# Transformer block with gated convolution and attention branches and a feed-forward

A Trainium2 kernel in Tile, and a series of changes to it. Each change is traced through the code, then its result is given.

The kernel runs one block: a normalised projection, a gated convolution branch, sixteen attention heads, gates that merge the branches, an output projection and a feed-forward layer. Most matmul operands go through `split`, where ScalarE writes a high part in F32R and VectorE the remainder; `product` accumulates high-high, high-low and low-high terms in PSUM. Many weights pass through the tags `raw`, `whi` and `wlo` of pool `wp`, four slots each, many reloaded activations through `raw` alone, and larger intermediates are stored in DRAM tiles. For the gate pairs, `token_forms` and `sums` build block sums of activations and weights, and the tiles from `quarter` carry the partial results to `dgate`. Inside `manual_schedule` the Activation, DVE and PE instructions keep the order of the code, while tracked dependencies make each instruction wait for its data and each first write wait for a free slot.

## The inputs

The reference program's inputs, by name, type and shape:

~~~text
x: float32 [1, 1024, 1024]
norm1_g: float32 [1, 1024]
w_in: float32 [1, 1024, 7168]
gate_b: float32 [1, 2048]
conv_w: float32 [1, 31, 1024]
conv_b: float32 [1, 1024]
conv_norm_g: float32 [1, 1024]
w_conv_out: float32 [1, 1024, 1024]
q_norm_g: float32 [1, 64]
k_norm_g: float32 [1, 64]
w_attn_out: float32 [1, 1024, 1024]
w_out: float32 [1, 1024, 1024]
norm2_g: float32 [1, 1024]
w_up: float32 [1, 1024, 5632]
ffn_conv_w: float32 [1, 3, 5632]
ffn_conv_b: float32 [1, 5632]
w_down: float32 [1, 2816, 1024]
~~~

## The kernel

This version passes the check below. Parts that the changes do not touch are left out, as marked.

~~~python
from collections import deque
from contextlib import ExitStack
import numpy as np
import concourse.bass as bass
import concourse.bacc as bacc
import concourse.tile as tile
from concourse import mybir
from concourse.bass_utils import run_bass_kernel_spmd
from concourse.masks import make_identity
from concourse._compat import with_exitstack
F32 = mybir.dt.float32
F32R = mybir.dt.float32r
AF = mybir.ActivationFunctionType
ALU = mybir.AluOpType
AX = mybir.AxisListType
PSUM = bass.MemoryType.PSUM
DRAM = bass.MemoryType.DRAM
P = 128
D = 1024
T = 1024
KT = D // P
H = 16
DH = 64
DFF = 2816
FT = DFF // P
CW = 31
FW = 3
EPS = 1e-6
LAG = 2
WARM = 7
FILL = (0.8, 2.2, 0.6, 0.6, 0.4, 1.7, 0.8, 0.9)
FIRST = 1.0
BACK = 5
SHARE = 0.6
PLAIN = (10, 11)
LATE = (12, 13, 14, 15)
PAIRS = ((0, 1), (2, 3), (4, 5), (6, 7), (8, 9))
COVER = 15
C_CW = 0
C_CB = C_CW + KT * CW
C_CG = C_CB + KT
C_GB = C_CG + KT
C_FW = C_GB + 2 * KT
C_FB = C_FW + 2 * FT * FW
C_QG = C_FB + 2 * FT
C_KG = C_QG + 1
C_N = C_KG + 1
@with_exitstack
def block_kernel(ctx: ExitStack, tc: tile.TileContext, x, xT, x0, g2, pack, mask,
                 w_first, w_ch, w_qkv, w_co, w_ao, w_o, w_up, w_down, out):
    nc = tc.nc
    act, dve, pool, pe, sp = nc.scalar, nc.vector, nc.gpsimd, nc.tensor, nc.sync
    cst = ctx.enter_context(tc.tile_pool(name="cst", bufs=1))
    wp = ctx.enter_context(tc.tile_pool(name="wp", bufs=1))
    psA = ctx.enter_context(tc.tile_pool(name="psA", bufs=2, space=PSUM))
    psB = ctx.enter_context(tc.tile_pool(name="psB", bufs=4, space=PSUM))
    dr = ctx.enter_context(tc.tile_pool(name="dr", bufs=1, space=DRAM))
    def big_ps(name):
        return psA.tile([P, T], F32, tag="A", name=name)
    def bank_ps(name):
        return psB.tile([P, 512], F32, tag="B", name=name)
    pk = cst.tile([P, C_N], F32, name="pk")
    ident = cst.tile([P, P], F32, name="ident")
    ones = cst.tile([P, P], F32, name="ones")
    mhalf = cst.tile([P, 8], F32, name="mhalf")
    qkg = cst.tile([P, 1], F32, name="qkg")
    def split(hi, lo, src):
        act.activation(hi, src, AF.Copy)
        dve.tensor_tensor(out=lo, in0=src, in1=hi.bitcast(F32), op=ALU.subtract)
    def stage(src, name):
        raw = wp.tile([P, 1024], F32, tag="raw", bufs=4, name=f"raw_{name}")
        sp.dma_start(raw.rearrange("p (a b) -> p a b", a=src.shape[1]) if len(src.shape) == 3 else raw, src)
        return raw
    def wsplit(src, name):
        hi = wp.tile([P, 1024], F32R, tag="whi", bufs=4, name=f"hi_{name}")[:, : src.shape[1]]
        lo = wp.tile([P, 1024], F32R, tag="wlo", bufs=4, name=f"lo_{name}")[:, : src.shape[1]]
        split(hi, lo, src)
        return hi, lo
    def wpiece(src, name, raw=None):
        raw = stage(src, name) if raw is None else raw
        hi, lo = wsplit(raw, name)
        if len(src.shape) == 3:
            hi = hi.rearrange("p (a b) -> p a b", a=src.shape[1])
            lo = lo.rearrange("p (a b) -> p a b", a=src.shape[1])
        return hi, lo
    def rstd_of(dst, ssq, n, tmp):
        dve.tensor_scalar(tmp, ssq, 1.0 / n, EPS, op0=ALU.mult, op1=ALU.add)
        pool.tensor_tensor(out=dst, in0=tmp, in1=mhalf[:, : tmp.shape[1]], op=ALU.pow)
# ... lines 89 to 96 left out
    def gemm_ch(ps, w, actT):
        for half in range(2):
            for _ in gemm_half(ps[:, half * 512 : half * 512 + 512], w, actT, half):
                pass
# ... lines 101 to 109 left out
    def product(o, wh, wl, bh, bl, start):
        for k in range(4):
            pe.matmul(o, wh[:, k, :], bh[:, k, :], start=(start and k == 0), stop=False, skip_group_check=not start)
            pe.matmul(o, wh[:, k, :], bl[:, k, :], start=False, stop=False, skip_group_check=not start)
            end = pe.matmul(o, wl[:, k, :], bh[:, k, :], start=False, stop=(k == 3), skip_group_check=not start)
        return end
    four = lambda t: t.rearrange("p (a b) -> p a b", b=P)
    def spill(dst, src):
        sp.dma_start(dst.bitcast(F32), src.bitcast(F32))
    def fetch(dst, src):
        sp.dma_start(dst.bitcast(F32), src.bitcast(F32))
    dq = [[dr.tile([P, 4, T], F32R, name=f"dq{i}_{a}") for a in range(2)] for i in range(2)]
    dk = [[dr.tile([P, 4, T], F32R, name=f"dk{i}_{a}") for a in range(2)] for i in range(2)]
    dv = [dr.tile([P, 8, 8, P], F32R, name=f"dv{i}") for i in range(2)]
    dh = dr.tile([P, KT, T], F32, name="dh")
    db12 = [dr.tile([P, 4, 512], F32R, name=f"db12_{i}") for i in range(2)]
    dgate = [dr.tile([P, T], F32, name=f"dgate{i}") for i in range(16)]
    da = dr.tile([P, KT, T], F32, name="da")
    dya = [dr.tile([P, T], F32, name=f"dya{i}") for i in range(8)]
    do_ = [dr.tile([P, KT, T], F32, name=f"do{i}") for i in range(2)]
    dff = [dr.tile([P, T], F32, name=f"dff{i}") for i in range(FT)]
    dx2 = [dr.tile([P, D], F32, name=f"dx2_{i}") for i in range(8)]
    dform = [[dr.tile([P, 1024], F32R, name=f"dform{f}_{i}") for i in range(7)] for f in range(3)]
    HALVES = (slice(0, 512), slice(512, 1024))
# ... lines 134 to 136 left out
    def ask_piece(hi, lo, src):
        pieces.append((hi, lo, src, count[2]))
        count[0] += 1
    half_done, highs = [], []
    def piece_low():
        while half_done:
            hi, lo, src = half_done.pop(0)
            dve.tensor_tensor(out=lo, in0=src, in1=hi.bitcast(F32), op=ALU.subtract)
            count[1] += 1
    def piece_high(age=0):
        if pieces and count[2] - pieces[0][3] >= age:
            hi, lo, src, _ = pieces.popleft()
            highs.append(act.activation(hi, src, AF.Copy))
            half_done.append((hi, lo, src))
    def one_piece():
        piece_low()
        piece_high()
        piece_low()
    def side_steps(hT, da, firsts, seconds):
        aT = []
        uses = []
        def ask_weights(src, name):
            raw = stage(src, name)
            hi = wp.tile([P, 1024], F32R, tag="whi", bufs=4, name=f"hi_{name}")
            lo = wp.tile([P, 1024], F32R, tag="wlo", bufs=4, name=f"lo_{name}")
# ... lines 162 to 164 left out
        def ask_conv(half, k):
            raw = stage(da[:, k : k + 2, half * 512 : half * 512 + 512], f"a{half}{k}")
            for i, c in enumerate(HALVES):
                ask_piece(aT[0][half][:, k + i, :], aT[1][half][:, k + i, :], raw[:, c])
            marks[half] = count[0]
        def gate(c, half):
            def go(w):
# ... lines 172 to 182 left out
                sg = cst.tile([P, 512], F32, tag="f2", bufs=2, name=f"gs_{c}_{half}")
# ... lines 184 to 187 left out
        def conv_out(c, half):
            def go(w):
# ... lines 190 to 196 left out
                ya = cst.tile([P, 512], F32, tag="f2", bufs=2, name=f"ya_{c}_{half}")
# ... lines 198 to 216 left out
        for i, (_, n, go) in enumerate(uses):
# ... lines 218 to 228 left out
            yield from go(w)
    def load_split(dst, src, half, name, ks=range(0, KT, 2)):
        for k in ks:
            raw = stage(src[:, k : k + 2, half * 512 : half * 512 + 512], f"{name}{half}{k}")
            split(dst[0][half][:, k : k + 2, :], dst[1][half][:, k : k + 2, :],
                  raw.rearrange("p (a b) -> p a b", a=2))
    edge = ctx.enter_context(tc.tile_pool(name="edge", bufs=1, side="right"))
    edge.tile([P, 248], F32, name="edge")
    hb1_cm = tc.tile_pool(name="hb1", bufs=1, side="right", reuse_waits="tile")
    hb1 = hb1_cm.__enter__()
    def hb_tiles(pl, name):
        t = [[pl.tile([P, KT, 512], F32R, tag=f"hb{a}{h}", name=f"{name}{a}{h}") for a in range(2)]
             for h in range(2)]
        return [[t[h][a] for h in range(2)] for a in range(2)]
    p1a_cm = tc.tile_pool(name="ph1a", bufs=1, side="right")
    p1a = p1a_cm.__enter__()
    p1_cm = tc.tile_pool(name="ph1", bufs=1)
    p1 = p1_cm.__enter__()
    if True:
        t4 = lambda name, dt=F32: p1a.tile([P, 1024], dt, tag="t4", bufs=4, name=name)
        g1c = p1.tile([P, KT], F32, name="g1c")
        bias2 = p1.tile([P, KT], F32, name="bias2")
        xt_ = [[p1.tile([P, CW - 1 + T], F32, tag="apad", bufs=10, name=f"xT{half}_{i}") for i in range(4)]
# ... lines 252 to 257 left out
        raw0 = [wp.tile([P, 1024], F32, tag="raw", bufs=4, name=f"raw_gv{n}") for n in range(4)]
        def first_weights(k):
            for i, c in enumerate(sides(k)):
                sp.dma_start(of_piece(raw0, k)[:, c],
                             w_first[k].rearrange("p c -> (p c)").rearrange("(i p c) -> i p c", i=len(sides(k)), p=P)[i])
# ... lines 263 to 269 left out
        def natural(tt):
            xn[tt] = t4(f"xn_{tt}") if tt > 1 else p1.tile([P, CW - 1 + T], F32, tag="apad", bufs=10, name=f"xn_{tt}")[:, 0:T]
            return sp.dma_start(xn[tt], x[tt * P : (tt + 1) * P, :])
# ... lines 273 to 283 left out
        st1 = p1.tile([P, 2, 8], F32, name="st1")
        fr = p1.tile([P, 8], F32R, name="fr")
        ones_r = p1.tile([P, P], F32R, name="ones_r")
        def squares(tt):
            act.activation(xn[tt], xn[tt], AF.Square, accum_out=st1[:, 0, tt : tt + 1])
        def factors(half):
            c = slice(half * 4, half * 4 + 4)
            rstd_of(st1[:, 1, c], st1[:, 0, c], D, st1[:, 0, c])
        def spread(half):
            ps = bank_ps(f"psr_{half}")
            for i, dg in enumerate(dgs[half]):
                pe.matmul(ps, ones_r, dg, start=(i == 0), stop=(i == 1))
            return ps
        dgs = {}
        def diagonals(half):
            c = slice(4 * half, 4 * half + 4)
            dgs[half] = [p1.tile([P, 527], F32R, tag="csum", bufs=1, name=f"dg_{half}")[:, 0:512],
                         p1.tile([P, T], F32R, tag="sqacc", bufs=1, name=f"dgl_{half}")[:, 0:512]]
            def diagonal(out, f):
                dve.tensor_tensor(out=out.rearrange("p (a b) -> p a b", a=4), in0=ident.unsqueeze(1).to_broadcast([P, 4, P]),
                                  in1=f.unsqueeze(2).to_broadcast([P, 4, P]), op=ALU.mult)
# ... lines 305 to 309 left out
        def high(half, k, scale=None):
            kw = {} if scale is None else {"scale": scale}
            act.activation(hT[0][half][:, k, :], xk(half, k), AF.Copy, **kw)
        def raw_high(k):
            if k:
                high(0, k, g1c[:, k : k + 1])
            else:
                dve.tensor_scalar(hT[0][0][:, 0, :], xk(0, 0), xt_[0][0][:, 0:1], 1.0, op0=ALU.mult, op1=ALU.mult)
        def raw_low(k):
            dve.scalar_tensor_tensor(out=hT[1][0][:, k, :], in0=xk(0, k), scalar=g1c[:, k : k + 1],
                                     in1=hT[0][0][:, k, :].bitcast(F32), op0=ALU.mult, op1=ALU.subtract)
        def normed(half, k):
            dve.scalar_tensor_tensor(out=xk(half, k), in0=xk(half, k), scalar=g1c[:, k : k + 1],
                                     in1=rows[half], op0=ALU.mult, op1=ALU.mult)
        def low(half, k):
            return dve.tensor_tensor(out=hT[1][half][:, k, :], in0=xk(half, k), in1=hT[0][half][:, k, :].bitcast(F32),
                              op=ALU.subtract)
        wfirst = [[wp.tile([P, 1024], F32R, tag=t, bufs=4, name=f"{t}_gv{n}") for n in range(4)] for t in ("whi", "wlo")]
# ... lines 328 to 332 left out
        glu0 = {}
        def pair(c, half, ks, passes, which):
            o = glu0[c, half][which]
            at = slice((2 * c + which) * P, (2 * c + which + 1) * P)
# ... lines 337 to 342 left out
        def padded(c):
            a = p1.tile([P, CW - 1 + T], F32, tag="apad", bufs=10, name=f"apad_{c}")
            apad.append(a.rearrange("p (s m) -> p s m", s=2))
            pool.memset(apad[c][:, :, 0:15], 0.0)
# ... lines 347 to 366 left out
        ENG = mybir.EngineType
        HH, HL, LH = ((0, 0),), ((0, 1),), ((1, 0),)
        a, b = range(4), range(4, 8)
        with tc.manual_schedule(engines={ENG.Activation, ENG.DVE, ENG.PE}):
# ... lines 371 to 416 left out
            rows[0] = p1.tile([P, T], F32, tag="sqacc", bufs=1, name="rb")[:, 0:512]
# ... lines 418 to 457 left out
        sqacc = p1.tile([P, T], F32, tag="sqacc", bufs=1, name="sqacc")
        taps = pk[:, C_CW : C_CW + KT * CW].rearrange("p (c j) -> p c j", c=KT)
        both = p1.tile([P, KT, 16], F32, name="both")
        def conv_branch():
            dve.tensor_copy(both[:, :, 0:1], taps[:, :, 0:1])
            dve.tensor_tensor(out=both[:, :, 1:16], in0=taps[:, :, 2:31:2], in1=taps[:, :, 1:30:2], op=ALU.add)
            dve.tensor_scalar(bias2, pk[:, C_CB : C_CB + KT], 2.0, None, op0=ALU.mult)
            accs = []
            for c in range(8):
                acc = p1.tile([P, CW - 1 + T], F32, tag="apad", bufs=10, name=f"cacc_{c}")[:, 0:T]
                e, s_ = acc[:, 0:512], acc[:, 512:1024]
                o = p1.tile([P, 513], F32, tag="codd", bufs=2, name=f"codd_{c}")
                z = p1.tile([P, 527], F32, tag="csum", bufs=1, name=f"csum_{c}")
                ze, zo = apad[c][:, 0], apad[c][:, 1]
                we = lambda i: taps[:, c, 2 * i : 2 * i + 1]
                wo = lambda i: taps[:, c, 2 * i + 1 : 2 * i + 2]
                ws = lambda i: both[:, c, i : i + 1]
                act.activation(e, ze[:, 0:512], AF.Identity, bias=pk[:, C_CB + c : C_CB + c + 1], scale=we(0))
                act.activation(o, zo[:, 0:513], AF.Copy, scale=wo(0))
                for out_, src, w, n in ((e, ze, we, 16), (o, zo, wo, 15), (s_, z, ws, 16)):
                    size = out_.shape[1]
                    if src is zo:
                        dve.tensor_tensor(out=z, in0=ze, in1=zo, op=ALU.add)
                        act.activation(s_, z[:, 0:512], AF.Identity, bias=bias2[:, c : c + 1], scale=ws(0))
                    for i in range(1, n):
                        dve.scalar_tensor_tensor(out=out_, in0=src[:, i : i + size], scalar=w(i), in1=out_,
                                                 op0=ALU.mult, op1=ALU.add)
                dve.tensor_tensor(out=s_, in0=s_, in1=e, op=ALU.subtract)
                dve.tensor_tensor(out=s_, in0=s_, in1=o[:, 1:513], op=ALU.subtract)
                dve.tensor_tensor(out=e, in0=e, in1=o[:, 0:512], op=ALU.add)
                accs.append(acc)
                if c == 0:
                    act.activation(sqacc, acc, AF.Square)
                    continue
                for sq, src, cs in ((z[:, 0:512], s_, slice(512, 1024)), (o[:, 0:512], e, slice(0, 512))):
                    act.activation(sq, src, AF.Square)
                    dve.tensor_tensor(out=sqacc[:, cs], in0=sqacc[:, cs], in1=sq, op=ALU.add)
            return accs
        def qkv_head(ch, tt, ps):
# ... lines 497 to 503 left out
            sq = p1a.tile([P, 512], F32, tag="sq", bufs=2, name=f"sq_{ch}_{tt}")
            ss = p1.tile([P, 8], F32, tag="ss8", bufs=2, name=f"ss8_{ch}_{tt}")
            rs = p1.tile([P, 8], F32, tag="rs8", bufs=2, name=f"rs8_{ch}_{tt}")
# ... lines 507 to 509 left out
            qn = p1a.tile([P, 512], F32, tag="qn", bufs=3, name=f"qn_{ch}_{tt}")
# ... lines 511 to 513 left out
        def qkv_tail(ch, tt, qn):
# ... lines 515 to 518 left out
            qh = p1a.tile([P, 512], F32R, tag="qh", bufs=2, name=f"qh_{ch}_{tt}")
            ql = p1a.tile([P, 512], F32R, tag="ql", bufs=2, name=f"ql_{ch}_{tt}")
# ... lines 521 to 543 left out
        pT_cm = tc.tile_pool(name="phT", bufs=1, side="right", reuse_waits="tile")
# ... lines 545 to 548 left out
        def cover(n):
            for _ in range(n):
                next(early_gates)
                one_piece()
        left = [[hT[a][0][:, 4 * i : 4 * i + 4] for a in range(2)] for i in range(2)]
        b12 = [hT[a][1][:, 0:4] for a in range(2)]
        b22 = [hT[a][1][:, 4:8] for a in range(2)]
        form = {n: [pT.tile([P, 4, 512], F32R, name=f"g{n}{a}") for a in range(2)] for n in ("t1", "t2", "t4")}
        sub, add = ALU.subtract, ALU.add
        def gate_weights(c):
            v = stage(w_ch[16 + c], f"gw{c}")
            return v, wsplit(v, f"gw{c}")
        def gate_first(c, w):
# ... lines 562 to 566 left out
        turn, pool2 = [0], []
        def quarter(name):
            i = turn[0] = (turn[0] + 1) % 5
            if i < 2:
                return cst.tile([P, 512], F32, tag="f2", bufs=2, name=name)
            if pool2:
                return pool2[0].tile([P, 512], F32, tag="gq" if i < 4 else "p3", bufs=2 if i < 4 else 1, name=name)
            if i < 4:
                return p1.tile([P, 513], F32, tag="codd", bufs=2, name=name)[:, 0:512]
            return p1.tile([P, 527], F32, tag="csum", bufs=1, name=name)[:, 0:512]
        def token_forms(i):
            ks = slice(2 * i, 2 * i + 2)
            view = lambda t: t.rearrange("p (a b) -> p a b", a=2)
            load = lambda n, k, half: stage(dh[:, k + 2 * i : k + 2 * i + 2, half * 512 : half * 512 + 512], f"h{n}_{i}")
            r22, r12, r11, r21 = (load(n, k, half) for n, k, half in (("22", 4, 1), ("12", 0, 1), ("11", 0, 0), ("21", 4, 0)))
            tt = lambda o, a, b, op: dve.tensor_tensor(out=o, in0=a, in1=b, op=op)
            tt(r22, r22, r12, sub)
            tt(r12, r12, r11, sub)
            tt(r11, r22, r11, add)
            def rounded(dst, src):
                split(dst[0][:, ks], dst[1][:, ks], view(src))
            rounded(b12, r22)
            rounded(form["t1"], r12)
            tt(r21, r21, r11, sub)
            rounded(form["t2"], r11)
            return lambda: rounded(form["t4"], r21)
        def conv_factors():
            pss = bank_ps("pss")
            for tt in range(8):
                pe.matmul(pss[:, tt : tt + 1], sqacc[:, tt * P : (tt + 1) * P], ones[:, 0:1], start=True, stop=True)
            rs8 = p1.tile([P, 8], F32, name="crs8")
            cs8 = p1.tile([P, 8], F32, name="css8")
            rstd_of(rs8, pss[:, 0:8], D, cs8)
            return rs8
        def conv_spread(rs8):
            dgs = p1.tile([P, CW - 1 + T], F32, tag="apad", bufs=10, name="dgs")[:, 0:T].rearrange("p (a b) -> p a b", a=8)
# ... lines 603 to 610 left out
        def conv_result(c):
            ct = conv_acc[c]
            dve.tensor_tensor(out=ct, in0=ct, in1=sqacc, op=ALU.mult)
            ordered = conv_acc[c - 2] if c > 1 else p1.tile([P, CW - 1 + T], F32, tag="apad", bufs=10, name=f"ca_{c}")[:, 0:T]
            act.activation(turns(ordered), ct.rearrange("p (s m) -> p s m", s=2), AF.Silu,
                           scale=pk[:, C_CG + c : C_CG + c + 1])
            act.dma_start(da[:, c, :], ordered)
        def head(h):
            hp, r, g8 = h // 2, (h % 2) * DH, h // 8
            q = p2.tile([P, T], F32R, tag="q", bufs=2, name=f"q_{h}")
            kh = p2.tile([P, T], F32R, tag="kh", bufs=2, name=f"kh_{h}")
            kl = p2.tile([P, T], F32R, tag="kl", bufs=2, name=f"kl_{h}")
            m = p2.tile([P, T], F32, tag="m", bufs=2, name=f"m_{h}")
            for s in range(2):
                fetch(q[s * DH : (s + 1) * DH, :], dq[g8][s][r : r + DH, hp % 4, :])
                fetch(kh[s * DH : (s + 1) * DH, :], dk[g8][0][r : r + DH, hp % 4, :])
                fetch(kl[s * DH : (s + 1) * DH, :], dk[g8][1][r : r + DH, hp % 4, :])
            sp.dma_start(m, mask[h])
            return q, kh, kl, m
        cover(COVER)
        firsts = [gate_weights(a)[1] for a, _ in PAIRS[:2]]
        N = len(PAIRS)
        raws = [{} for _ in PAIRS]
        pw = [{} for _ in PAIRS]
        tiles = {}
        tt_ = lambda o, a, b, op: dve.tensor_tensor(out=o, in0=a, in1=b, op=op)
        def load(n, which):
            raws[n][which] = stage(w_ch[16 + PAIRS[n][which]], f"g{which}_{n}")
        def sums(n):
            v, g = raws[n][0], raws[n][1]
            s = raws[n][2] = wp.tile([P, 1024], F32, tag="raw", bufs=4, name=f"gs_{n}")
            tt_(s[:, 0:512], g[:, 0:512], g[:, 512:], add)
            tt_(s[:, 512:], s[:, 0:512], v[:, 0:512], sub)
            tt_(g[:, 0:512], v[:, 0:512], g[:, 0:512], sub)
            tt_(v[:, 512:], v[:, 512:], s[:, 512:], sub)
        def parts(n, which, name):
            src = raws[n][which] if which != "s4" else raws[n][0][:, 512:]
            pw[n][name] = [four(t) for t in wsplit(src, f"{name}_{n}")]
        ENG = mybir.EngineType
        hand = {ENG.Activation, ENG.DVE, ENG.PE}
        with tc.manual_schedule(engines=hand):
            token_forms(0)()
            fourth = token_forms(1)
            load(0, 0)
            load(0, 1)
            sums(0)
            parts(0, 2, "s12")
            fourth()
            parts(0, 1, "s3")
        with tc.issue_after(settled1.ins):
            conv_acc = conv_branch()
        cover(16 * len(PLAIN) - COVER)
        for _ in early_gates:
            pass
        xz, c11 = {}, {}
        def begun(n):
            c11[n] = quarter(f"c11_{n}")
            act.activation(c11[n], xz[n][:, 0:512], AF.Copy)
            tt_(c11[n], xz[n][:, 512:1024], c11[n], add)
            sp.dma_start(dgate[PAIRS[n][0]][:, 0:512], c11[n])
        with tc.manual_schedule(engines=hand):
            for n in range(2):
                xz[n] = gate_first(n, firsts[n])
                begun(n)
            load(1, 0)
            for n, (a, b) in enumerate(PAIRS):
                X = xz[n][:, 0:512]
                Y = bank_ps(f"gy_{n}")
                (sh, sl), (gh, gl) = pw[n]["s12"], pw[n]["s3"]
                inner = 0 < n < N - 1
                if n + 2 < N:
                    load(n + 2, 0)
                if n == 3:
                    p1_cm.__exit__(None, None, None)
                    p2_cm = tc.tile_pool(name="ph2", bufs=1, reuse_waits="tile")
                    p2 = p2_cm.__enter__()
                    pool2.append(p2)
                    tiles[0] = head(0)
                if n + 1 < N:
                    load(n + 1, 1)
                parts(n, "s4", "s4")
                if inner:
                    parts(n + 1, 0, "v")
                product(X, sh[:, 4:8], sl[:, 4:8], *form["t2"], False)
                c12 = quarter(f"c12_{n}")
                act.activation(c12, X, AF.Copy)
                product(Y, sh[:, 0:4], sl[:, 0:4], *form["t1"], True)
                p5 = quarter(f"p5_{n}")
                act.activation(p5, Y, AF.Copy)
                if n == 0:
                    rs8 = conv_factors()
                if n == 1:
                    conv_spread(rs8)
                if 0 < n < 3:
                    for c in range(4 * n - 4, 4 * n):
                        conv_result(c)
                product(X, gh[:, 0:4], gl[:, 0:4], *b12, False)
                c22 = quarter(f"c22_{n}")
                tt_(c22, X, p5, add)
                sp.dma_start(dgate[b][:, 512:1024], c22)
# ... lines 711 to 719 left out
                else:
                    product(Y, *pw[n]["s4"], *b22, False)
                    tt_(c12, Y, c12, add)
                    if n + 1 < N:
                        parts(n + 1, 2, "s12")
                product(X, gh[:, 4:8], gl[:, 4:8], *form["t4"], False)
                c21 = quarter(f"c21_{n}")
                act.activation(c21, X, AF.Copy)
                sp.dma_start(dgate[b][:, 0:512], c21)
                if inner:
                    product(Y, *pw[n]["s4"], *b22, False)
                if n + 1 < N:
                    parts(n + 1, 1, "s3")
                if inner:
                    tt_(c12, Y, c12, add)
                sp.dma_start(dgate[a][:, 512:1024], c12)
        for i in range(2):
            fetch(b12[i], db12[i])
        pT_cm.__exit__(None, None, None)
    p2b_cm = tc.tile_pool(name="ph2b", bufs=1, side="right", reuse_waits="tile")
    p2b = p2b_cm.__enter__()
    if True:
# ... lines 742 to 744 left out
        def ready2(tag, shape, dt, bufs, name):
            return laid.pop(tag) if tag in laid else (p2b if tag in ("ph", "pl", "ot") else p2).tile(shape, dt, tag=tag, bufs=bufs, name=name)
        def values(h):
            vals[h] = p2b.tile([P, 8, P], F32R, tag="v", bufs=2, name=f"v_{h}")
            fetch(vals[h], dv[h // 8][:, h % 8, :, :])
        def score(h, tiles, i):
            q, kh, kl, m = tiles
            nk = (i + 1) * P
# ... lines 753 to 762 left out
            dve.tensor_tensor_reduce(out=pt, in0=s[:, :nk], in1=m[:, u0 : u0 + nk], scale=-1.0, scalar=3e38,
                                     op0=ALU.add, op1=ALU.min, accum_out=st[:, 0:1])
            return pt, st
        def powers(pt, st):
            act.activation(pt, pt, AF.Exp, bias=st[:, 0:1], scale=-1.0, accum_out=st[:, 1:2])
        def share(pt, st):
            dve.reciprocal(st[:, 2:3], st[:, 1:2])
            pool.tensor_scalar(pt, pt, st[:, 2:3], 1.0, op0=ALU.mult, op1=ALU.mult)
        def flip(h, half, pts, kt):
            q0 = max(0, kt - half * 4)
            pp = bank_ps(f"pp_{h}_{half}_{kt}")
            for qb in range(q0, 4):
                pe.transpose(pp[:, qb * P : (qb + 1) * P], pts[qb][:, kt * P : (kt + 1) * P], ident)
            ph = ready2("ph", [P, 512], F32R, 4, f"ph_{h}_{half}_{kt}")
            pl = ready2("pl", [P, 512], F32R, 4, f"pl_{h}_{half}_{kt}")
            c = slice(q0 * P, 512)
            split(ph[:, c], pl[:, c], pp[:, c])
            return kt, ph, pl, c
        outs, read_out = {}, {}
        def weigh(h, half, v, kt, ph, pl, c):
            nkt = half * 4 + 4
            if kt == 0:
                outs[h, half] = bank_ps(f"o_{h}_{half}")
            o = outs[h, half]
            pe.matmul(o[:, c], v[:, kt, :], ph[:, c], start=(kt == 0), stop=False)
            pe.matmul(o[:, c], v[:, kt, :], pl[:, c], start=False, stop=(kt == nkt - 1))
            return (h, half) if kt == nkt - 1 else None
        def result(h, half):
            r = (h % 2) * DH
            o = outs.pop((h, half))
            cs = slice(half * 512, half * 512 + 512)
            tmp = ready2("ot", [P, 512], F32, 4, f"ot_{h}_{half}")
            read_out[h, half] = act.activation(tmp, o, AF.Copy)
            for i in range(2):
                sp.dma_start(do_[i][r : r + DH, h // 2, cs], tmp[i * DH : (i + 1) * DH, :])
        credit = [0.0]
        def fill(n):
            credit[0] += n
            while credit[0] >= 1.0:
                credit[0] -= 1.0
                next(gates, None)
# ... lines 804 to 806 left out
        values(0)
        for tag, n, dt, bufs in (("ph", 512, F32R, 4), ("pl", 512, F32R, 4),
                                 *((f"p{i}", (i + 1) * P, F32, 1) for i in (7, 6, 5, 4)), ("ot", 512, F32, 4),
                                 *((f"p{i}", (i + 1) * P, F32, 1) for i in range(4)), ("st", 32, F32, 4)):
            laid[tag] = ready2(tag, [P, n], dt, bufs, f"{tag}_first")
        ENG = mybir.EngineType
        with tc.manual_schedule(engines={ENG.Activation, ENG.DVE, ENG.PE}):
            pend = []
            for at in range(len(slots) + BACK + 1):
                count[2] += 1
                cur = slots[at] if at < len(slots) else None
                rate = FILL[at % 8] + FIRST * (at < 6) if cur else 4
                if cur is not None:
                    h, half, n = cur
                    if (half, n) == (0, 2) and h + 1 < H:
                        tiles[h + 1] = head(h + 1)
                    if (half, n) == (1, 2) and h + 1 < H:
                        values(h + 1)
                    new = score(h, tiles[h], half * 4 + n)
                    pts[h, half, n] = new[0]
                if late is not None:
                    share(*late)
                if len(pieces) > 2:
                    piece_high(2)
                fill(rate * SHARE)
                flips = []
                if BACK <= at < len(slots) + BACK:
                    h, half, n = slots[at - BACK]
                    nkt = half * 4 + 4
                    row4 = [pts[h, half, i] for i in range(4)]
                    for kt in range(n * nkt // 4, (n + 1) * nkt // 4):
                        flips.append((h, half, vals[h], *flip(h, half, row4, kt)))
                for w in pend:
                    done = weigh(*w) or done
                pend = flips
                late = None
                if done is not None:
                    result(*done)
                    done = None
                if cur is not None:
                    powers(*new)
                    late = new
                piece_low()
                fill(rate * (1 - SHARE))
# ... lines 851 to 856 left out
    hb2 = ctx.enter_context(tc.tile_pool(name="hb2", bufs=1, reuse_waits="tile"))
    p3_cm = tc.tile_pool(name="ph3", bufs=1, reuse_waits="tile")
    p3 = p3_cm.__enter__()
    if True:
        oT = hb_tiles(hb2, "oT")
        def load_heads(half):
            for k in range(0, KT, 2):
                raw, low = (stage(do_[i][:, k : k + 2, half * 512 : half * 512 + 512], f"o{i}_{half}{k}") for i in range(2))
                dve.tensor_tensor(out=raw, in0=raw, in1=low, op=ALU.add)
                split(oT[0][half][:, k : k + 2, :], oT[1][half][:, k : k + 2, :], raw.rearrange("p (a b) -> p a b", a=2))
        load_heads(0)
        ao_raw = [stage(w_ao[c], f"ao{c}") for c in range(2)]
        load_heads(1)
        mT = hb_tiles(hb1, "mT")
        gb2 = p3.tile([P, D], F32, name="gb2")
        sp.dma_start(gb2, bass.AP(tensor=g2.tensor, offset=g2.offset, ap=[[0, P], [1, D]]))
        def merge(c, w, half, between=None):
            cs = slice(half * 512, half * 512 + 512)
            gg = p3.tile([P, 3, 512], F32, tag="e", bufs=3, name=f"gg_{c}_{half}")
            ga, gb, ya = gg[:, 0], gg[:, 1], gg[:, 2]
            sp.dma_start(ga, dgate[c][:, cs])
            sp.dma_start(gb, dgate[8 + c][:, cs])
            sp.dma_start(ya, dya[c][:, cs])
            with tc.issue_after((read_out[H - 1, 1] if c or half else highs[-2]).ins):
                act.activation(ga, ga, AF.Sigmoid, bias=pk[:, C_GB + c : C_GB + c + 1])
                act.activation(gb, gb, AF.Sigmoid, bias=pk[:, C_GB + 8 + c : C_GB + 9 + c])
            dve.tensor_tensor(out=ya, in0=ya, in1=ga, op=ALU.mult)
            yp = bank_ps(f"yb_{c}_{half}")
            for _ in gemm_half(yp, w, oT, half):
                pass
            with ExitStack() as behind:
                if between is not None:
                    between(behind)
                dve.tensor_tensor(out=gb, in0=yp, in1=gb, op=ALU.mult)
                dve.tensor_tensor(out=ya, in0=ya, in1=gb, op=ALU.add)
                hi, lo = mT[0][half][:, c, :], mT[1][half][:, c, :]
                return (act.activation(hi, ya, AF.Copy),
                        dve.tensor_tensor(out=lo, in0=ya, in1=hi.bitcast(F32), op=ALU.subtract))
        def wo_piece(j, i, behind=None):
            raw = stage(w_o[j, :, 2 * i : 2 * i + 2, :], f"wo{j}_{i}")
            hi = wp.tile([P, 1024], F32R, tag="whi", bufs=4, name=f"hi_wo{j}_{i}")
            lo = wp.tile([P, 1024], F32R, tag="wlo", bufs=4, name=f"lo_wo{j}_{i}")
            high_ = act.activation(hi, raw, AF.Copy)
            low_ = dve.tensor_tensor(out=lo, in0=raw, in1=hi.bitcast(F32), op=ALU.subtract)
            if behind is not None:
                behind.enter_context(tc.issue_after(high_.ins))
                behind.enter_context(tc.issue_after(low_.ins))
            return [t.rearrange("p (a b) -> p a b", a=2) for t in (hi, lo)]
        wo_first = []
        for c0 in (0, 4):
            ws = [wpiece(w_ao[c], f"ao{c}", ao_raw.pop(0) if ao_raw else None) for c in range(c0, c0 + 4)]
            for half in range(2):
                for c in range(c0, c0 + 4):
                    if c < 6 or not half:
                        merge(c, ws[c - c0], half)
        wo_first += [wo_piece(0, 0), wo_piece(0, 1)]
        merge(6, ws[2], 1)
        with ExitStack() as behind:
            wo_first.append(wo_piece(0, 2, behind))
            merged = merge(7, ws[3], 1, lambda b: wo_first.append(wo_piece(0, 3, b)))
        def forms_ahead(f):
            v = stage(w_up[f], f"fv{f}")
            r = hb2.tile([P, 4, 1024], F32R, tag="hb00" if f == 2 else "hb10", name=f"formr{f}")
            if f < 2:
                g = stage(w_up[FT + f], f"fg{f}")
                t = hb2.tile([P, 4, 1024], F32R, tag=f"hb{f}1", name=f"form{f}")
            else:
# ... lines 924 to 926 left out
            s1, s2 = s[:, 0:512], s[:, 512:]
            tt = lambda o, a, b, op: dve.tensor_tensor(out=o, in0=a, in1=b, op=op)
            if f:
                split(r[:, 2], r[:, 3], v)
            if f == 2:
                for i in range(2):
# ... lines 933 to 947 left out
        ss2 = p3.tile([P, 8, 2], F32, name="ss2")
# ... lines 949 to 959 left out
        def split_lefts():
            for kh in range(2):
                for q in (slice(0, 2), slice(2, 4)):
                    split(lefts[kh][:, 0, q, :], lefts[kh][:, 1, q, :], raws[0][:, kh, q, :])
        def wo_tile(j, tt, wpieces):
            x2 = p3.tile([P, 3, 512], F32, tag="e", bufs=3, name=f"x2_{j}_{tt}")
# ... lines 966 to 971 left out
        def wo_add(j, tt, x2, ps):
            dve.tensor_tensor(out=x2[:, j], in0=ps, in1=x2[:, j], op=ALU.add)
            sp.dma_start(dx2[tt][:, j * 512 : j * 512 + 512], x2[:, j])
            act.activation(ps, x2[:, j], AF.Square, accum_out=ss2[:, tt, j : j + 1])
        def wo_rstd(tt):
            s1 = p3.tile([P, 2], F32, tag="s1", bufs=2, name=f"s1_{tt}")
# ... lines 978 to 980 left out
        def wo_scaled(x2, s1):
            dve.scalar_tensor_tensor(out=x2[:, 0:3:2], in0=x2[:, 0:2], scalar=s1[:, 1:2],
                                     in1=gb2.rearrange("p (a b) -> p a b", a=2), op0=ALU.mult, op1=ALU.mult)
# ... lines 984 to 989 left out
        raws = [hb2.tile([P, 2, 4, 512], F32, tag=f"hb{a}0", name=f"h2raw{a}") for a in range(2)]
        lefts = [hb2.tile([P, 2, 4, 512], F32R, tag=f"hb{a}1", name=f"h2left{a}") for a in range(2)]
# ... lines 992 to 1001 left out
        def up_weights(f):
            v = stage(w_up[f], f"uv{f}")
            return v, wsplit(v, f"uv{f}")
        def up_half(o, w, i):
            product(o, four(w[0])[:, 4 * i : 4 * i + 4], four(w[1])[:, 4 * i : 4 * i + 4], *left[i], True)
# ... lines 1007 to 1011 left out
        def up_sums(f, v):
            g = stage(w_up[FT + f], f"ug{f}")
            s = wp.tile([P, 1024], F32, tag="raw", bufs=4, name=f"s12_{f}")
# ... lines 1015 to 1023 left out
        def fetched(f, i, name):
            hi = wp.tile([P, 1024], F32R, tag="whi", bufs=4, name=f"hi_{name}{f}")
            lo = wp.tile([P, 1024], F32R, tag="wlo", bufs=4, name=f"lo_{name}{f}")
# ... lines 1027 to 1029 left out
        def fetched4(f):
            hi = wp.tile([P, 1024], F32R, tag="whi", bufs=4, name=f"hi_s4_{f}")[:, 0:512]
            lo = wp.tile([P, 1024], F32R, tag="wlo", bufs=4, name=f"lo_s4_{f}")[:, 0:512]
# ... lines 1033 to 1037 left out
        def high(n, src, q):
            act.activation(blocks[n][:, 0, :, q], src, AF.Copy)
        def low(n, src, q):
            dve.tensor_tensor(out=blocks[n][:, 1, :, q], in0=src, in1=blocks[n][:, 0, :, q].bitcast(F32), op=sub)
        ENG = mybir.EngineType
        with tc.manual_schedule(engines={ENG.Activation, ENG.DVE, ENG.PE}):
# ... lines 1044 to 1069 left out
            t1 = [view(wp.tile([P, 1024], F32, tag="raw", bufs=4, name=f"cb_t1_{i}")) for i in range(2)]
            xc = wp.tile([P, 1024], F32, tag="raw", bufs=4, name="xc")
            hb1_cm.__exit__(None, None, None)
            p4r_cm = tc.tile_pool(name="ph4r", bufs=1, side="right", reuse_waits="tile")
            p4r = p4r_cm.__enter__()
            t3 = [view(p4r.tile([P, 1024], F32, tag="st", bufs=2, name=f"cb_t3_{i}")) for i in range(2)]
            blocks = {n: p4r.tile([P, 2, 4, 512], F32R, name=f"blk_{n}") for n in ("t1", "t3", "t2")}
# ... lines 1077 to 1095 left out
            p4_cm = tc.tile_pool(name="ph4", bufs=1, reuse_waits="tile")
            p4 = p4_cm.__enter__()
            for n in ("b22", "t4"):
                blocks[n] = p4.tile([P, 2, 4, 512], F32R, name=f"blk_{n}")
# ... lines 1100 to 1120 left out
            X, Z = xz0[:, 0:512], xz0[:, 512:1024]
            Y = bank_ps("y_0")
# ... lines 1123 to 1125 left out
            p5 = cst.tile([P, 512], F32, tag="f2", bufs=2, name="p5_0")
# ... lines 1127 to 1133 left out
            u0 = hb2.tile([P, 4, T], F32, tag="hb00", name="u_0")
# ... lines 1135 to 1144 left out
    if True:
# ... lines 1146 to 1158 left out
        def up_rest(f, xz, sw, gw, s4):
            u = hb2.tile([P, 4, T], F32, tag=f"hb{f % 2}0", name=f"u_{f}")
            uv, ug = u[:, 0], u[:, 1]
            p5 = cst.tile([P, 512], F32, tag="f2", bufs=2, name=f"p5_{f}")
            X, Z = xz if f == 2 else (xz[:, 0:512], xz[:, 512:1024])
            Y = bank_ps(f"y_{f}")
# ... lines 1165 to 1181 left out
        HF, G = FT // 2, 2
        groups = [range(f, min(f + G, HF)) for f in range(0, HF, G)]
        def wload(k, j, fs, pl):
            raw = pl.tile([P, G * 512], F32, tag="raw" if pl is wp else "wr", bufs=4,
# ... lines 1186 to 1190 left out
        for f in range(FT):
            if f == FT - 1:
                for a, fs in enumerate(groups[:2]):
                    e = hb2.tile([P, 4, 1024], F32R, tag=f"hb{a}1", name=f"early{a}")
# ... lines 1195 to 1215 left out
    with tc.tile_pool(name="ph5", bufs=1, reuse_waits="tile") as p5_:
        keep3 = {}
        xs_ = [big_ps(f"dx_{n}") for n in range(2)]
        X = [t[:, h * 512 : h * 512 + 512] for t in xs_ for h in range(2)]
        Y = [bank_ps(f"dy_{n}") for n in range(4)]
        def gload(k, half, fs, dst=None):
            raw = dst if dst is not None else p5_.tile([P, G * 512], F32, tag="gr", bufs=4, name=f"gr{k}{half}_{fs[0]}")
# ... lines 1223 to 1225 left out
        def gsplit(src, name):
            n = src.shape[1]
            hi = p5_.tile([P, G * 512], F32R, tag="gh", bufs=4, name=f"gh_{name}")[:, :n]
            lo = p5_.tile([P, G * 512], F32R, tag="gl", bufs=4, name=f"gl_{name}")[:, :n]
# ... lines 1230 to 1242 left out
        def residual(half, n, j):
            r = p5_.tile([P, 512], F32, tag="res", bufs=4, name=f"res_{half}_{n}_{j}")
            sp.dma_start(r, dx2[half * 4 + n][:, j * 512 : j * 512 + 512])
            return r
        def hold(name, banks, rs):
            for n in range(4):
                tt(keep3[name][n], banks[n], rs[n], add)
# ... lines 1250 to 1269 left out
        def emit(o, half, n, j, cols=slice(0, 512), queue=sp):
            queue.dma_start(out[(half * 4 + n) * P : (half * 4 + n + 1) * P, j * 512 + cols.start : j * 512 + cols.stop],
                            o[:, cols])
        ha = hb2.tile([P, 8, 512], F32, tag="hb01", name="held_a")
        hb = hb2.tile([P, 8, 512], F32, tag="hb11", name="held_b")
# ... lines 1275 to 1277 left out
        SP = 8 * 512
        kept = {n: (hb2.tile([P, SP], F32, tag=f"hb{i}0", name=f"{n}a"), p5_.tile([P, HF * 512 - SP], F32, name=f"{n}b"))
                for i, n in enumerate(("s2", "t2"))}
        def part(n, fs):
            a, b = fs[0] * 512, (fs[-1] + 1) * 512
            return kept[n][0][:, a:b] if b <= SP else kept[n][1][:, a - SP : b - SP]
# ... lines 1284 to 1354 left out
_NAMES = ["x", "xT", "x0", "g2", "pack", "mask", "w_first", "w_ch", "w_qkv", "w_co", "w_ao", "w_o", "w_up", "w_down"]
# ... lines 1356 to 1362 left out
def _layout(a):
# ... lines 1364 to 1368 left out
    pack = np.concatenate([
# ... lines 1370 to 1373 left out
        np.tile(a["q_norm_g"][0], 2)[:, None], np.tile(a["k_norm_g"][0], 2)[:, None],
# ... lines 1375 to 1395 left out
def kernel(**inputs):
    arrays = _layout(inputs)
    nc = bacc.Bacc("TRN2", target_bir_lowering=False, num_devices=1, dynamic_dma_scratch_size=1024)
    args = [nc.dram_tensor(n, arrays[n].shape, mybir.dt.from_np(arrays[n].dtype), kind="ExternalInput").ap()
            for n in _NAMES]
    out = nc.dram_tensor("out", (T, D), F32, kind="ExternalOutput").ap()
# ... lines 1402 to 1406 left out
~~~

## The check

Each version is built for the chip and then run in the instruction-level simulator with its race detector on. The run must end, and the outputs must be finite and agree with the reference within bounds. A version can fail by a data race (a PSUM bank conflict among them), a semaphore race, a deadlock, NaN or inf, wrong values, a read of memory that it has not written, or a refusal by the build. The simulator fills memory that was never written with NaN and refuses most reads of bytes that still belong to an earlier tile. Tile gives a tile its slot at its first write; tiles of one tag take their slots in the order in which the code first writes them, while other ready work may be reordered; a deadlock over slots is found when the kernel is built.

## Change 1, to the kernel above

~~~diff
--- before.py
+++ after.py
@@ -578,18 +578,22 @@
             ks = slice(2 * i, 2 * i + 2)
             view = lambda t: t.rearrange("p (a b) -> p a b", a=2)
             load = lambda n, k, half: stage(dh[:, k + 2 * i : k + 2 * i + 2, half * 512 : half * 512 + 512], f"h{n}_{i}")
-            r22, r12, r11, r21 = (load(n, k, half) for n, k, half in (("22", 4, 1), ("12", 0, 1), ("11", 0, 0), ("21", 4, 0)))
+            r22, r12, r11 = (view(load(n, k, half)) for n, k, half in (("22", 4, 1), ("12", 0, 1), ("11", 0, 0)))
+            r21 = form["t4"][1][:, ks]
+            sp.dma_start(r21.bitcast(F32), dh[:, 4 + 2 * i : 6 + 2 * i, 0:512])
             tt = lambda o, a, b, op: dve.tensor_tensor(out=o, in0=a, in1=b, op=op)
-            tt(r22, r22, r12, sub)
-            tt(r12, r12, r11, sub)
-            tt(r11, r22, r11, add)
+            tt(r11, r12, r11, sub)
+            tt(r12, r22, r12, sub)
+            tt(r22, r22, r11, sub)
             def rounded(dst, src):
-                split(dst[0][:, ks], dst[1][:, ks], view(src))
-            rounded(b12, r22)
-            rounded(form["t1"], r12)
-            tt(r21, r21, r11, sub)
-            rounded(form["t2"], r11)
-            return lambda: rounded(form["t4"], r21)
+                split(dst[0][:, ks], dst[1][:, ks], src)
+            rounded(b12, r12)
+            rounded(form["t1"], r11)
+            rounded(form["t2"], r22)
+            def fourth():
+                tt(r22, r21.bitcast(F32), r22, sub)
+                rounded(form["t4"], r22)
+            return fourth
         def conv_factors():
             pss = bank_ps("pss")
             for tt in range(8):
@@ -649,13 +653,13 @@
         ENG = mybir.EngineType
         hand = {ENG.Activation, ENG.DVE, ENG.PE}
         with tc.manual_schedule(engines=hand):
-            token_forms(0)()
-            fourth = token_forms(1)
+            fourths = [token_forms(i) for i in range(2)]
             load(0, 0)
             load(0, 1)
+            fourths[0]()
             sums(0)
             parts(0, 2, "s12")
-            fourth()
+            fourths[1]()
             parts(0, 1, "s3")
         with tc.issue_after(settled1.ins):
             conv_acc = conv_branch()
~~~

The change loads the r21 blocks into the low half of form["t4"], reorders the sums in token_forms, and postpones both fourth steps, with r22 kept until then. Two things are to be checked: whether every raw tile requested before fourths[0]() finds one of the four slots free while r22 is held, and whether r22 still holds the form["t2"] sum and r21 is intact when fourth subtracts them.

Each `token_forms` call now stages three tiles of tag `raw`, which has `bufs=4`. In pass 0, r12 and r11 are last read by `rounded(b12, r12)` and `rounded(form["t1"], r11)`; only r22 is kept. Pass 1 puts its r22 in the fourth slot and its r12 and r11 in the two given up. Its own roundings free those two again for `load(0, 0)` and `load(0, 1)`. The slots then hold two r22 and two weight tiles, and `fourths[0]()` asks for no fifth. It releases the first r22, and `sums(0)` takes that slot.

With r11 already r12 - r11, `tt(r22, r22, r11, sub)` leaves r22 - r12 + r11, the sum rounded into `form["t2"]`. `rounded` only reads its source, so r22 keeps it until `fourth`. r21 lies in `form["t4"][1][:, ks]`, blocks 0:2 and 2:4, so the passes do not meet. Before the subtraction only the DMA writes there; the low part of `rounded(form["t4"], r22)` overwrites it after the subtraction on DVE.

Verdict: it passes the check.

Result: the version passed the check.

## Change 2, to the kernel above

~~~diff
--- before.py
+++ after.py
@@ -585,11 +585,15 @@
             tt(r11, r22, r11, add)
             def rounded(dst, src):
                 split(dst[0][:, ks], dst[1][:, ks], view(src))
+            def last():
+                tt(r21, r21, r11, sub)
+                rounded(form["t4"], r21)
             rounded(b12, r22)
             rounded(form["t1"], r12)
-            tt(r21, r21, r11, sub)
+            if not i:
+                last()
             rounded(form["t2"], r11)
-            return lambda: rounded(form["t4"], r21)
+            return last
         def conv_factors():
             pss = bank_ps("pss")
             for tt in range(8):
@@ -649,7 +653,7 @@
         ENG = mybir.EngineType
         hand = {ENG.Activation, ENG.DVE, ENG.PE}
         with tc.manual_schedule(engines=hand):
-            token_forms(0)()
+            token_forms(0)
             fourth = token_forms(1)
             load(0, 0)
             load(0, 1)
~~~

The change puts the r21 subtraction and the form["t4"] rounding into last, run inside token_forms for the first pass and after sums(0) for the second. Two things are to be checked: whether the four raw slots cover every tile still needed when sums(0) first writes its own, and whether last runs exactly once per pass with r11 still holding the form["t2"] sum.

In pass 1, `if not i:` skips `last`, which is returned as `fourth`. It reads r11 and r21, so these two keep their `raw` slots until `fourth()`. The roundings into `b12` and `form["t1"]` free r22 and r12, and `load(0, 0)` and `load(0, 1)` take those slots. All four are now held: r11, r21, v and g. `sums(0)` then asks for a fifth tile, `gs_0`, first written on DVE by `tt_(s[:, 0:512], g[:, 0:512], g[:, 512:], add)`.

The circle closes there. v and g are operands of `sums(0)` itself, so neither can leave before it. r11 and r21 leave only after `last`, whose subtraction stands on DVE behind `sums(0)` in the `manual_schedule` order. DVE waits for a slot that only its own later work releases.

`last` itself runs once per pass: inside the call for pass 0, whose returned function is not called, and through `fourth()` for pass 1. `rounded` only reads r11, so the sum is intact. The slots alone stop the build.

Verdict: it deadlocks.

Result: the version deadlocked.

~~~text
DeadlockException: Deadlock detected!
Tile gs_0_3480 (needed by I-3481, InstTensorTensor from kernel.py::640) is waiting for a slot of tag 'raw' of pool 'wp' (bufs=4); all of that tag's slots are held by raw_g0_0_3476, raw_g1_0_3478, raw_h11_1_3463, raw_h21_1_3465.
If the tiles on a line above must be live at the same time, raise bufs= for their tag or give some of them another tag.
  line 1406, in kernel: with tile.TileContext(nc, schedule_with_timeline_sim=True) as tc:
~~~

## Change 3, to the kernel above

~~~diff
--- before.py
+++ after.py
@@ -583,13 +583,11 @@
             tt(r22, r22, r12, sub)
             tt(r12, r12, r11, sub)
             tt(r11, r22, r11, add)
-            def rounded(dst, src):
+            for dst, src in ((form["t2"], r11), (form["t1"], r12), (b12, r22)):
+                if src is r22:
+                    tt(r21, r21, r11, sub)
                 split(dst[0][:, ks], dst[1][:, ks], view(src))
-            rounded(b12, r22)
-            rounded(form["t1"], r12)
-            tt(r21, r21, r11, sub)
-            rounded(form["t2"], r11)
-            return lambda: rounded(form["t4"], r21)
+            split(form["t4"][0][:, ks], form["t4"][1][:, ks], view(r21))
         def conv_factors():
             pss = bank_ps("pss")
             for tt in range(8):
@@ -649,13 +647,12 @@
         ENG = mybir.EngineType
         hand = {ENG.Activation, ENG.DVE, ENG.PE}
         with tc.manual_schedule(engines=hand):
-            token_forms(0)()
-            fourth = token_forms(1)
+            for i in range(2):
+                token_forms(i)
             load(0, 0)
             load(0, 1)
             sums(0)
             parts(0, 2, "s12")
-            fourth()
             parts(0, 1, "s3")
         with tc.issue_after(settled1.ins):
             conv_acc = conv_branch()
~~~

The change rounds form["t2"], form["t1"] and b12 in that order and finishes form["t4"] within each token_forms call, so no fourth step is postponed. Two things are to be checked: whether r11 still holds the full sum when it is subtracted from r21, and whether the raw tiles of each pass have their last readers ahead of the first writes that need their slots.

`tt(r11, r22, r11, add)` leaves the full sum in r11. The loop then splits r11 into `form["t2"]`; `split` reads its source in an activation and a subtraction and writes only the two destinations. The r12 turn does not touch r11. On the third turn `src is r22` is true, and `tt(r21, r21, r11, sub)` runs before r22 is split. r11 therefore still holds the sum, and the subtraction happens once per call.

Each call stages four tiles of tag `raw`, which has four slots. r12 is last read in the second turn, r11 by the subtraction, r22 in the third turn, and r21 by the closing split into `form["t4"]`. All four last readers stand inside the call. Pass 1's tiles wait only for instructions of pass 0, which precede its own in the fixed order. After pass 1 all four slots come free, while `load(0, 0)`, `load(0, 1)` and the tile of `sums(0)` ask for three. Both halves of `form["t4"]`, blocks 0:2 and 2:4, are written before the pair loop reads them.

Verdict: it passes the check.

Result: the version passed the check.

## Change 4, to the kernel above

~~~diff
--- before.py
+++ after.py
@@ -585,11 +585,15 @@
             tt(r11, r22, r11, add)
             def rounded(dst, src):
                 split(dst[0][:, ks], dst[1][:, ks], view(src))
+            def last():
+                tt(r21, r21, r11, sub)
+                rounded(form["t4"], r21)
             rounded(b12, r22)
             rounded(form["t1"], r12)
-            tt(r21, r21, r11, sub)
+            if not i:
+                last()
             rounded(form["t2"], r11)
-            return lambda: rounded(form["t4"], r21)
+            return last
         def conv_factors():
             pss = bank_ps("pss")
             for tt in range(8):
~~~

The change moves the r21 subtraction and the form["t4"] rounding into last, which token_forms runs itself when i is 0 and returns in both cases. Two things are to be checked: whether r11 is subtracted from r21 exactly once in each pass, given the call token_forms(0)(), and whether a raw slot is free for the tile of sums(0) while last still needs its inputs.

With i equal to 0, `token_forms` runs `last()` itself and also returns it, and the trailing parentheses of `token_forms(0)()` run it again. `rounded(form["t2"], r11)` in between only reads r11, so r21 loses the sum twice and blocks 0:2 of `form["t4"]` are rounded from a wrong value. Pass 1 subtracts once, in `fourth()`. The double subtraction is a fault, but it shows only when values are computed; a deadlock over slots is found at the build, so it is met first.

In pass 1, `last` waits for `fourth()` and needs r11 and r21. The roundings of r22 and r12 free two of the four `raw` slots, and `load(0, 0)` and `load(0, 1)` fill them. `sums(0)` first writes `gs_0` on DVE with no slot left. Its operands v and g cannot leave before it, and r11 and r21 leave only after `last`, which stands behind `sums(0)` on DVE in the fixed order. Each waits for the other.

Verdict: it deadlocks.

Result: the version deadlocked.

~~~text
DeadlockException: Deadlock detected!
Tile gs_0_3483 (needed by I-3484, InstTensorTensor from kernel.py::640) is waiting for a slot of tag 'raw' of pool 'wp' (bufs=4); all of that tag's slots are held by raw_g0_0_3479, raw_g1_0_3481, raw_h11_1_3466, raw_h21_1_3468.
If the tiles on a line above must be live at the same time, raise bufs= for their tag or give some of them another tag.
  line 1406, in kernel: with tile.TileContext(nc, schedule_with_timeline_sim=True) as tc:
~~~

## Change 5, on top of change 1

This one passes the check and is taken as given; some later changes start from it.

~~~diff
--- before.py
+++ after.py
@@ -28,10 +28,9 @@
 EPS = 1e-6
 LAG = 2
 WARM = 7
-FILL = (0.8, 2.2, 0.6, 0.6, 0.4, 1.7, 0.8, 0.9)
-FIRST = 1.0
+FRONT = (1, 1, 0, 0, 0, 1, 0, 1)
+BEHIND = (1, 1, 1, 1, 0, 1, 1, 0)
 BACK = 5
-SHARE = 0.6
 PLAIN = (10, 11)
 LATE = (12, 13, 14, 15)
 PAIRS = ((0, 1), (2, 3), (4, 5), (6, 7), (8, 9))
@@ -564,14 +563,14 @@
                 product(xz[:, i * 512 : i * 512 + 512], four(w[0])[:, 4 * i : 4 * i + 4], four(w[1])[:, 4 * i : 4 * i + 4],
                         *left[i], True)
             return xz
-        turn, pool2 = [0], []
+        pool2 = []
         def quarter(name):
-            i = turn[0] = (turn[0] + 1) % 5
-            if i < 2:
+            kind = name.split("_")[0]
+            if kind in ("c11", "c21"):
                 return cst.tile([P, 512], F32, tag="f2", bufs=2, name=name)
             if pool2:
-                return pool2[0].tile([P, 512], F32, tag="gq" if i < 4 else "p3", bufs=2 if i < 4 else 1, name=name)
-            if i < 4:
+                return pool2[0].tile([P, 512], F32, tag="gq" if kind == "c12" else "p3", bufs=2 if kind == "c12" else 1, name=name)
+            if kind == "c12":
                 return p1.tile([P, 513], F32, tag="codd", bufs=2, name=name)[:, 0:512]
             return p1.tile([P, 527], F32, tag="csum", bufs=1, name=name)[:, 0:512]
         def token_forms(i):
@@ -689,9 +688,10 @@
                     p2_cm = tc.tile_pool(name="ph2", bufs=1, reuse_waits="tile")
                     p2 = p2_cm.__enter__()
                     pool2.append(p2)
-                    tiles[0] = head(0)
                 if n + 1 < N:
                     load(n + 1, 1)
+                if n == 3:
+                    tiles[0] = head(0)
                 parts(n, "s4", "s4")
                 if inner:
                     parts(n + 1, 0, "v")
@@ -709,9 +709,8 @@
                     for c in range(4 * n - 4, 4 * n):
                         conv_result(c)
                 product(X, gh[:, 0:4], gl[:, 0:4], *b12, False)
-                c22 = quarter(f"c22_{n}")
-                tt_(c22, X, p5, add)
-                sp.dma_start(dgate[b][:, 512:1024], c22)
+                tt_(p5, X, p5, add)
+                sp.dma_start(dgate[b][:, 512:1024], p5)
                 if n + 1 < N:
                     sums(n + 1)
                 if inner:
@@ -780,9 +779,10 @@
             ph = ready2("ph", [P, 512], F32R, 4, f"ph_{h}_{half}_{kt}")
             pl = ready2("pl", [P, 512], F32R, 4, f"pl_{h}_{half}_{kt}")
             c = slice(q0 * P, 512)
-            split(ph[:, c], pl[:, c], pp[:, c])
+            act.activation(ph[:, c], pp[:, c], AF.Copy)
+            lows.append(dve.tensor_tensor(out=pl[:, c], in0=pp[:, c], in1=ph[:, c].bitcast(F32), op=ALU.subtract))
             return kt, ph, pl, c
-        outs, read_out = {}, {}
+        outs, read_out, lows = {}, {}, []
         def weigh(h, half, v, kt, ph, pl, c):
             nkt = half * 4 + 4
             if kt == 0:
@@ -799,11 +799,8 @@
             read_out[h, half] = act.activation(tmp, o, AF.Copy)
             for i in range(2):
                 sp.dma_start(do_[i][r : r + DH, h // 2, cs], tmp[i * DH : (i + 1) * DH, :])
-        credit = [0.0]
         def fill(n):
-            credit[0] += n
-            while credit[0] >= 1.0:
-                credit[0] -= 1.0
+            for _ in range(n):
                 next(gates, None)
         slots = [(h, half, n) for h in range(H) for half in range(2) for n in range(4)]
         pts = {}
@@ -819,7 +816,7 @@
             for at in range(len(slots) + BACK + 1):
                 count[2] += 1
                 cur = slots[at] if at < len(slots) else None
-                rate = FILL[at % 8] + FIRST * (at < 6) if cur else 4
+                front, behind = (FRONT[at % 8], BEHIND[at % 8] ) if cur else (2, 2)
                 if cur is not None:
                     h, half, n = cur
                     if (half, n) == (0, 2) and h + 1 < H:
@@ -832,7 +829,7 @@
                     share(*late)
                 if len(pieces) > 2:
                     piece_high(2)
-                fill(rate * SHARE)
+                fill(front)
                 flips = []
                 if BACK <= at < len(slots) + BACK:
                     h, half, n = slots[at - BACK]
@@ -851,7 +848,7 @@
                     powers(*new)
                     late = new
                 piece_low()
-                fill(rate * (1 - SHARE))
+                fill(behind)
                 piece_high(2)
             for _ in gates:
                 piece_low()
~~~

## Change 6, to the kernel above

~~~diff
--- before.py
+++ after.py
@@ -564,14 +564,14 @@
                 product(xz[:, i * 512 : i * 512 + 512], four(w[0])[:, 4 * i : 4 * i + 4], four(w[1])[:, 4 * i : 4 * i + 4],
                         *left[i], True)
             return xz
-        turn, pool2 = [0], []
+        pool2 = []
         def quarter(name):
-            i = turn[0] = (turn[0] + 1) % 5
-            if i < 2:
+            kind = name.split("_")[0]
+            if kind in ("c11", "c21"):
                 return cst.tile([P, 512], F32, tag="f2", bufs=2, name=name)
             if pool2:
-                return pool2[0].tile([P, 512], F32, tag="gq" if i < 4 else "p3", bufs=2 if i < 4 else 1, name=name)
-            if i < 4:
+                return pool2[0].tile([P, 512], F32, tag="gq" if kind == "c12" else "p3", bufs=2 if kind == "c12" else 1, name=name)
+            if kind == "c12":
                 return p1.tile([P, 513], F32, tag="codd", bufs=2, name=name)[:, 0:512]
             return p1.tile([P, 527], F32, tag="csum", bufs=1, name=name)[:, 0:512]
         def token_forms(i):
~~~

The change replaces quarter's five-step rotation by a choice of tag from the first part of the tile's name. Two things are to be checked: whether p5 and c22, which share the single slot of csum and later of p3, are never needed at the same time, and whether c11 and c21 find their f2 slots released by earlier tiles in the fixed order.

The names `p5_0` and `c22_0` give the kinds `p5` and `c22`, which match neither `("c11", "c21")` nor `"c12"`. At n = 0 `pool2` is empty, so both fall to the last line of `quarter`, tag `csum` of `p1` with `bufs=1`. `act.activation(p5, Y, AF.Copy)` writes p5 first and takes the one slot. Then `tt_(c22, X, p5, add)` is the first write of c22 and also a reader of p5.

This single instruction needs two tiles live where one slot exists. c22 gets its slot only when p5 is released; p5 is released only after its last reader; that reader is the instruction waiting for c22's slot. DVE cannot pass it. The `p3` tag has the same count of one, but it is used only from n = 3.

For `f2`, c11_0 and c11_1 take the two slots, and `begun` stores each right after its sum. c21 is stored directly behind its copy. Those releases need nothing later, so the break is at `csum`.

Verdict: it deadlocks.

Result: the version deadlocked.

~~~text
DeadlockException: Deadlock detected!
Tile c22_0_4147 (needed by I-4148, InstTensorTensor from kernel.py::636) is waiting for a slot of tag 'csum' of pool 'ph1' (bufs=1); all of that tag's slots are held by p5_0_4120.
If the tiles on a line above must be live at the same time, raise bufs= for their tag or give some of them another tag.
  line 1402, in kernel: with tile.TileContext(nc, schedule_with_timeline_sim=True) as tc:
~~~

## Change 7, on top of change 5

~~~diff
--- before.py
+++ after.py
@@ -799,8 +799,11 @@
             read_out[h, half] = act.activation(tmp, o, AF.Copy)
             for i in range(2):
                 sp.dma_start(do_[i][r : r + DH, h // 2, cs], tmp[i * DH : (i + 1) * DH, :])
+        credit = [0.0]
         def fill(n):
-            for _ in range(n):
+            credit[0] += n
+            while credit[0] >= 1.0:
+                credit[0] -= 1.0
                 next(gates, None)
         slots = [(h, half, n) for h in range(H) for half in range(2) for n in range(4)]
         pts = {}
@@ -862,11 +865,15 @@
         oT = hb_tiles(hb2, "oT")
         def load_heads(half):
             for k in range(0, KT, 2):
-                raw, low = (stage(do_[i][:, k : k + 2, half * 512 : half * 512 + 512], f"o{i}_{half}{k}") for i in range(2))
-                dve.tensor_tensor(out=raw, in0=raw, in1=low, op=ALU.add)
-                split(oT[0][half][:, k : k + 2, :], oT[1][half][:, k : k + 2, :], raw.rearrange("p (a b) -> p a b", a=2))
+                src = [do_[i][:, k : k + 2, half * 512 : half * 512 + 512] for i in range(2)]
+                raw = stage(src[0], f"o_{half}{k}").rearrange("p (a b) -> p a b", a=2)
+                hi, lo = (oT[i][half][:, k : k + 2, :] for i in range(2))
+                fetch(lo, src[1])
+                with tc.issue_after(lows[min(len(lows) - 1, len(lows) - 9 + k)].ins):
+                    dve.tensor_tensor(out=raw, in0=raw, in1=lo.bitcast(F32), op=ALU.add)
+                    split(hi, lo, raw)
         load_heads(0)
-        ao_raw = [stage(w_ao[c], f"ao{c}") for c in range(2)]
+        ao_first = [wpiece(w_ao[c], f"ao{c}") for c in range(4)]
         load_heads(1)
         mT = hb_tiles(hb1, "mT")
         gb2 = p3.tile([P, D], F32, name="gb2")
@@ -905,7 +912,7 @@
             return [t.rearrange("p (a b) -> p a b", a=2) for t in (hi, lo)]
         wo_first = []
         for c0 in (0, 4):
-            ws = [wpiece(w_ao[c], f"ao{c}", ao_raw.pop(0) if ao_raw else None) for c in range(c0, c0 + 4)]
+            ws = [wpiece(w_ao[c], f"ao{c}") for c in range(c0, c0 + 4)] if c0 else ao_first
             for half in range(2):
                 for c in range(c0, c0 + 4):
                     if c < 6 or not half:
~~~

The change restores the credit counter in fill, fetches the second attention part into oT's low tile, orders load_heads after recorded flip instructions, and splits four w_ao pieces before load_heads(1). Two things are to be checked: whether lo keeps the fetched part until the addition into raw has read it, and whether the four early w_ao pieces obtain raw, whi and wlo slots without waiting on later work.

`fetch(lo, src[1])` fills a [128, 2, 512] slice of `oT[1][half]`, and the addition into raw reads it. The next writer of those bytes is the subtraction in `split(hi, lo, raw)`. It needs hi, which the activation makes from raw, which needs the addition. The order fetch, addition, copy, subtraction is thus forced by data, and the slices of different k and half are disjoint. `lows` holds 12 entries per head, 192 in all, so the indices `len(lows) - 9 + k` are valid; the edges point to earlier DVE instructions, which wait for nothing in `load_heads`, and so they form no circle.

`load_heads(0)` asks for four `raw` tiles, `ao_first` for four and `load_heads(1)` for four; each is last read by the split in its own step. `ao_first` takes four `whi` and four `wlo`, exactly the slots of those tags. `load_heads(1)` asks for neither, and the pieces of c0 = 4 are asked only after the merges that read these. In `fill`, n is 0, 1 or 2, so the counter gives the same n steps as the loop it replaces.

Verdict: it passes the check.

Result: the version passed the check.

## Change 8, on top of change 5

~~~diff
--- before.py
+++ after.py
@@ -563,14 +563,14 @@
                 product(xz[:, i * 512 : i * 512 + 512], four(w[0])[:, 4 * i : 4 * i + 4], four(w[1])[:, 4 * i : 4 * i + 4],
                         *left[i], True)
             return xz
-        pool2 = []
+        turn, pool2 = [0], []
         def quarter(name):
-            kind = name.split("_")[0]
-            if kind in ("c11", "c21"):
+            i = turn[0] = (turn[0] + 1) % 5
+            if i < 2:
                 return cst.tile([P, 512], F32, tag="f2", bufs=2, name=name)
             if pool2:
-                return pool2[0].tile([P, 512], F32, tag="gq" if kind == "c12" else "p3", bufs=2 if kind == "c12" else 1, name=name)
-            if kind == "c12":
+                return pool2[0].tile([P, 512], F32, tag="gq" if i < 4 else "p3", bufs=2 if i < 4 else 1, name=name)
+            if i < 4:
                 return p1.tile([P, 513], F32, tag="codd", bufs=2, name=name)[:, 0:512]
             return p1.tile([P, 527], F32, tag="csum", bufs=1, name=name)[:, 0:512]
         def token_forms(i):
@@ -862,11 +862,15 @@
         oT = hb_tiles(hb2, "oT")
         def load_heads(half):
             for k in range(0, KT, 2):
-                raw, low = (stage(do_[i][:, k : k + 2, half * 512 : half * 512 + 512], f"o{i}_{half}{k}") for i in range(2))
-                dve.tensor_tensor(out=raw, in0=raw, in1=low, op=ALU.add)
-                split(oT[0][half][:, k : k + 2, :], oT[1][half][:, k : k + 2, :], raw.rearrange("p (a b) -> p a b", a=2))
+                src = [do_[i][:, k : k + 2, half * 512 : half * 512 + 512] for i in range(2)]
+                raw = stage(src[0], f"o_{half}{k}").rearrange("p (a b) -> p a b", a=2)
+                hi, lo = (oT[i][half][:, k : k + 2, :] for i in range(2))
+                fetch(lo, src[1])
+                with tc.issue_after(lows[min(len(lows) - 1, len(lows) - 9 + k)].ins):
+                    dve.tensor_tensor(out=raw, in0=raw, in1=lo.bitcast(F32), op=ALU.add)
+                    split(hi, lo, raw)
         load_heads(0)
-        ao_raw = [stage(w_ao[c], f"ao{c}") for c in range(2)]
+        ao_first = [wpiece(w_ao[c], f"ao{c}") for c in range(4)]
         load_heads(1)
         mT = hb_tiles(hb1, "mT")
         gb2 = p3.tile([P, D], F32, name="gb2")
@@ -905,7 +909,7 @@
             return [t.rearrange("p (a b) -> p a b", a=2) for t in (hi, lo)]
         wo_first = []
         for c0 in (0, 4):
-            ws = [wpiece(w_ao[c], f"ao{c}", ao_raw.pop(0) if ao_raw else None) for c in range(c0, c0 + 4)]
+            ws = [wpiece(w_ao[c], f"ao{c}") for c in range(c0, c0 + 4)] if c0 else ao_first
             for half in range(2):
                 for c in range(c0, c0 + 4):
                     if c < 6 or not half:
~~~

The change returns quarter to its five-step rotation, fetches the second attention part into oT's low tile, orders load_heads after recorded flip instructions, and splits four w_ao pieces before load_heads(1). Two things are to be checked: whether the rotation, at no more than four requests per pair, always reaches a tag with a free slot, and whether lo holds the complete part from do_ when it is added into raw.

A pair asks `quarter` for c12, p5, c21 and at most one c11, since the c22 sum already goes into p5. The rotation covers five slots: two of `f2`, two of `codd` or `gq`, one of `csum` or `p3`. A request finds a slot at the latest when the tiles of five and more requests before it are done, and at most four requests per pair put those tiles in an earlier pair or ahead of the loop. There c12 ended with the closing store to `dgate[a]`, and p5, c11 and c21 with the store behind their last write. None of these waits on the new request.

`result` stores rows `r : r + DH` of `do_[1]`, with r at 0 or 64, into block `h // 2`, so four heads fill all 128 partitions of blocks k and k + 1. The Trainium skill's DMA page, "DMA: Bandwidth & Descriptors", states that a full completion count means the data has landed. `do_` is a tracked tile, so `fetch(lo, src[1])` waits for those stores, and the addition waits for the fetch. Only the later subtraction of `split` overwrites lo, after the addition has read it.

Verdict: it passes the check.

Result: the version passed the check.
